# A change to a kernel

A Trainium2 kernel in raw Bass. Each change is traced through the code before it is run; then its result is given, and at the end why.

## The inputs

From the reference program:

~~~python
D_MODEL = 1024
BATCH = 1
SEQ = 256
DEPTH = 2
ATT_HEADS = 8
ATT_HEAD_DIM = 64
ATT_WIDTH = ATT_HEADS * ATT_HEAD_DIM
MOBA_BLOCK = 256
MOBA_TOPK = 3
MOBA_Q_CHUNK = 32
RET_HEADS = 4
RET_HEAD_DIM = 128
RET_WIDTH = RET_HEADS * RET_HEAD_DIM
RET_CHUNK = 128
ROPE_BASE = 10000.0
IN_PROJ_WIDTH = 3 * ATT_WIDTH + 4 * RET_WIDTH
D_FF = 2816
N_EXPERTS = 8
TOP_K = 2
EXPERT_D_FF = 2816
MOE_GROUP = 128
EPS = 1e-6
HEAD_DIM = 64
BLOCK_Q = 128
ROPE_THETA = 10000.0
GRID_W = 64
N_EVEN = (DEPTH + 1) // 2
N_ODD = DEPTH // 2
GMLP_GROUPS = 8
GMLP_GROUP_DIM = 64
GMLP_CHUNK = 128
GMLP_WIDTH = GMLP_GROUPS * GMLP_GROUP_DIM
DIFF_HEADS = 4
DIFF_D = 64
DIFF_V = 2 * DIFF_D
MLA_HEADS = 8
MLA_Q_RANK = 256
MLA_KV_RANK = 128
MLA_NOPE = 64
MLA_ROPE = 32
MLA_V = 64
GQA_Q_HEADS = 8
GQA_KV_HEADS = 2
GQA_GROUP = GQA_Q_HEADS // GQA_KV_HEADS
GQA_DIM = 64
EVEN_IN = 2 * GMLP_WIDTH + 2 * DIFF_HEADS * 2 * DIFF_D + DIFF_HEADS * DIFF_V
EVEN_OUT = GMLP_WIDTH + DIFF_HEADS * DIFF_V
def setup_inputs(seed=0):
    out = dict(first_inputs(seed))
    for name, value in second_inputs(seed + 1).items():
        if name != "x":
            out[name + "_2"] = value
    return out
def setup_inputs(seed=0):
    import zlib
    import numpy as np
    out = dict(_drawn_inputs(seed))
    spreads = {}
    factors = {'ret_out_g': 3.069,
     'ffn1_norm_2': 5.212,
     'ffn2_norm_2': 6.627,
     'ev_norm_2': 3.275,
     'ev_sgu_norm_2': 8.0,
     'ev_b_s_2': 7.55,
     'ev_q_norm_2': 8.0,
     'ev_k_norm_2': 8.0,
     'ev_lam_q1_2': 57.346,
     'ev_lam_k1_2': 56.753,
     'ev_lam_q2_2': 8.0,
     'ev_lam_k2_2': 5.119,
     'ev_sub_norm_2': 23.388,
     'od_norm_2': 8.0,
     'od_cq_norm_2': 8.0,
     'od_ckv_norm_2': 8.0,
     'od_mla_q_norm_2': 8.0,
     'od_mla_k_norm_2': 8.0,
     'od_gqa_q_norm_2': 8.0,
     'od_gqa_k_norm_2': 8.0}
    for name, (base, spread) in spreads.items():
        noise = np.random.default_rng([zlib.crc32(name.encode()), seed]).standard_normal(out[name].shape)
        drawn = base * np.exp(spread * noise) if base else spread * noise
        out[name] = __import__('jax').numpy.asarray(drawn.astype(out[name].dtype))
    for name, factor in factors.items():
        out[name] = (out[name] * factor).astype(out[name].dtype)
    return out
~~~

## The kernel

This version passes the check below. Parts that the changes do not touch are left out, as marked.

~~~python
import numpy as np
import concourse.bass as bass
import concourse.mybir as mybir
from concourse.alu_op_type import AluOpType as ALU
F32 = mybir.dt.float32
F32R = mybir.dt.float32r
BF16 = mybir.dt.bfloat16
U32 = mybir.dt.uint32
ACTF = mybir.ActivationFunctionType
AX = mybir.AxisListType
ds = bass.ds
P = 128
S = 256
NT = S // P
D = 1024
KD = D // P
FF = 2816
STEP_F = 256
STEPS = FF // STEP_F
NE = 8
SLAB = 512
RAW, SPL = 12, 6
# ... lines 23 to 37 stand in the diff
    def need(self, *marks):
        for sem, value in marks:
            if self.seen.get(sem.name, 0) < value:
                self.q.wait_ge(sem, value)
                self.seen[sem.name] = value
    def did(self, ins):
        ins.then_inc(self.sem, 1)
        self.count += 1
        return (self.sem, self.count)
    def run(self, marks, op, *args, **kw):
        self.need(*marks)
        return self.did(op(*args, **kw))
def program(nc, io, out, upto=13):
    sp, act, pe, dve = nc.sync, nc.scalar, nc.tensor, nc.vector
    SP, ACT, PE, DVE = (Engine(nc, q, n) for q, n in
                        ((sp, "sp_count"), (act, "act_count"), (pe, "pe_count"), (dve, "dve_count")))
    compute = (mybir.EngineType.Activation, mybir.EngineType.PE, mybir.EngineType.DVE)
    def sb(name, shape, dt=F32):
        return nc.alloc_sbuf_tensor(name, shape, dt)
    def over(name, shape, base, skip=0, dt=F32):
        return nc.alloc_sbuf_tensor_at(name, shape, dt, offset=base + skip)
    def sem(name):
        return nc.alloc_semaphore(name)
    raw = [sb(f"raw{i}", [P, 1024]) for i in range(RAW)]
    hi = [sb(f"hi{i}", [P, 1024], F32R) for i in range(SPL)]
    lo = [sb(f"lo{i}", [P, 1024], F32R) for i in range(SPL)]
    x = sb("x_res", [P, NT, D])
    gates = sb("gates", [P, 2, D])
    at_gates = nc.sbuf_base - 8192
    xn = sb("xn", [P, NT, D])
    at_xn = nc.sbuf_base - 8192
    aT = [sb("aT_hi", [P, KD, S], F32R), sb("aT_lo", [P, KD, S], F32R)]
    at = nc.sbuf_base
    proj = sb("proj", [P, NT, 3584])
    at_proj = at
    at = nc.sbuf_base
    qkT = sb("qkT", [P, 16, S])
    at_qkT = at
    at = nc.sbuf_base
    probs = sb("probs", [P, 2, NT * S])
    at_probs = at
    probsT = sb("probsT", [P, 2, NT * S])
    tables = sb("tables_sb", [P, sum(TABLES.values())])
    cols = sb("cols_sb", [P, P])
    rows = sb("rows", [P, sum(n for _, n in ROWS)])
    small = sb("small", [P, 256])
    gain_cols = sb("gain_cols", [P, 16])
    mod_cols = sb("mod_cols", [P, 32])
    zeros = sb("zeros", [1, SLAB], BF16)
    ones = sb("ones", [1, P])
    mod_rows = over("mod_rows", [P, 6 * D], at_proj)
    cs_wide = over("cs_wide", [P, KD, P], at_proj, 24 * 1024)
    silu_g = over("silu_g", [P, NT, STEP_F], at_proj)
    hid = over("hid", [P, NT, STEP_F], at_proj, 2048)
    hidT = [over("hidT_hi", [P, 2 * S], at_proj, 4096, F32R), over("hidT_lo", [P, 2 * S], at_proj, 6144, F32R)]
    cT = [over("cT_hi", [P, KD, P], at_qkT, 0, F32R), over("cT_lo", [P, KD, P], at_qkT, 4096, F32R)]
    vec_rows = over("vec_rows", [P, P], at_proj)
    bias_row = over("bias_row", [1, 2 * D], at_qkT, 8192)
    bias_ss2 = over("bias_ss2", [1, 2 * D], at_probs)
    rope_tmp = over("rope_tmp", [P, 2048], at_probs)
    k_full = over("k_full", [P, NT, 768], at_gates)
    probs_d = over("probs_d", [P, 4, NT * S], at_gates)
# ... lines 100 to 105 stand in the diff
    hT_full = over("hT_full", [P, KD, S], at_qkT)
    w_s = over("w_s", [P, 8, P], at_probs)
    w_sT = over("w_sT", [P, 8, P], at_probs, 4096)
    final_g = over("final_g", [P, D], at_probs)
    psum = [nc.alloc_psum_tensor(f"bank{i}", [P, 512], F32) for i in range(8)]
    col_at, n = {}, 0
    for name, k in COLUMNS:
        col_at[name] = n
        n += k
    n_cols = n
    row_at, n = {}, 0
# ... lines 117 to 123 left out
    def table(name):
        return tables[:, tab_at[name]:tab_at[name] + TABLES[name]]
    def col(name, k):
        return cols[:, col_at[name] + k:col_at[name] + k + 1]
    def row(name):
        return rows[:, row_at[name]:row_at[name] + dict(ROWS)[name]]
    ident = table("ident")
# ... lines 131 to 137 left out
    raw_full = [sem(f"raw_full{i}") for i in range(RAW)]
    hi_done, lo_done, unit_free = sem("hi_done"), sem("lo_done"), sem("unit_free")
    stage_units = [48, 36, FFN_UNITS, 48, 36, NE * FFN_UNITS, 0, FFN_UNITS, 28, FFN_UNITS, FFN_UNITS, 23, FFN_UNITS]
    total = sum(stage_units[:upto])
    st = {"load": 0, "split": 0, "use": 0, "lap": 0, "sp_lap": 0}
    def load(*parts):
        u, lap = st["load"], st["sp_lap"]
        st["load"] += 1
        slot = u % RAW
        if u >= RAW:
            sp.wait_ge(lo_done, u - RAW + 1 + 12 * lap)
        for dst, src in parts:
            sp.dma_start(dst(raw[slot]), src).then_inc(raw_full[slot], 32 // len(parts))
    def split_one():
        u, lap = st["split"], st["lap"]
        st["split"] += 1
        act.wait_ge(raw_full[u % RAW], 32 * (u // RAW + 1) + 32 * lap)
        if u >= SPL:
            act.wait_ge(unit_free, u - SPL + 1 + 12 * lap)
        act.activation(hi[u % SPL][:, :], raw[u % RAW][:, :], ACTF.Copy).then_inc(hi_done, 1)
        dve.wait_ge(hi_done, u + 1 + 12 * lap)
        dve.tensor_tensor(lo[u % SPL][:, :], raw[u % RAW][:, :], hi[u % SPL][:, :].bitcast(F32),
                          ALU.subtract).then_inc(lo_done, 1)
# ... lines 161 to 163 left out
    def unit(u, k=2, width=512):
        return [s[u % SPL][:, 0:k * width].rearrange("p (k n) -> p k n", k=k) for s in (hi, lo)]
    def passes(bank, left, right, first, last):
        for n, (a, b) in enumerate(((0, 0), (0, 1), (1, 0))):
            ins = pe.matmul(bank, left[a], right[b], start=first and n == 0, stop=last and n == 2)
        return ins
    def proj_load(w, c0, width, kd=KD):
        v = w[:, c0:c0 + width].rearrange("(k p) n -> p k n", p=P)
        for k in range(0, kd, 2):
            load((lambda r: r[:, :].rearrange("p (k n) -> p k n", k=2)[:, :, 0:width], v[:, k:k + 2, :]))
    bank_mark = [()] * 8
    def slab(width, evacuate, marks=(), kd=KD):
        u = st["use"]
        n_units = kd // 2
        split_to(u + n_units)
        for t in range(NT):
            PE.need(*bank_mark[t])
            for j in range(n_units):
                if t == 0:
                    pe.wait_ge(lo_done, u + j + 1)
                w = unit(u + j)
                for kk in range(2):
                    k = 2 * j + kk
                    if t == 0 and marks:
                        PE.need(marks[k])
                    ins = passes(psum[t][:, 0:width], [a[:, k, t * P:(t + 1) * P] for a in aT],
                                 [r[:, kk, 0:width] for r in w], k == 0, k == kd - 1)
                if t == NT - 1:
                    ins.then_inc(unit_free, 1)
            if t == 0:
                mark0 = PE.did(ins)
                bank_mark[0] = evacuate(0, psum[0][:, 0:width], mark0)
# ... lines 196 to 207 stand in the diff
            w = unit(u + j)
            for kk in range(2):
                k = 2 * j + kk
                if marks:
                    PE.need(marks[k])
                ins = passes(psum[t][:, :], [a[:, k, t * P:(t + 1) * P] for a in aT],
                             [r[:, kk, :] for r in w], k == 0, k == KD - 1)
# ... lines 215 to 257 stand in the diff
            for t in range(NT):
                for half in range(2):
                    ins = passes(psum[4 + 2 * t + half][:, :],
                                 [a[:, f * S + t * P:f * S + (t + 1) * P] for a in hidT],
                                 [r[:, half * SLAB:(half + 1) * SLAB] for r in w], False,
                                 last and f == 1)
            ins.then_inc(unit_free, 1)
    def ffn_load(gate, up, down):
        def gu(c):
            for k in range(UNITS_GU):
                load((lambda r: r[:, :].rearrange("p (k n) -> p k n", k=2)[:, :, 0:STEP_F], gate(c, 2 * k)),
                     (lambda r: r[:, :].rearrange("p (k n) -> p k n", k=2)[:, :, STEP_F:], up(c, 2 * k)))
        def dn(c):
            for f in range(2):
                load((lambda r: r[:, :], down(c, f)))
        gu(0)
        base, lap = st["load"], st["sp_lap"]
        with sp.Fori(0, (STEPS - 1) // 2) as i:
            st["sp_lap"] = lap + i
            for b in range(2):
                gu(2 * i + b + 1)
# ... lines 279 to 300 stand in the diff
            look_ahead(UNITS_D)
            pe_turn(g - 1, lap)
            hidT_split(u, g - 1, lap)
            pe_gate_up(1, u, g, lap)
            silu_mul(0, None, g, lap, weight)
            look_ahead(UNITS_GU)
            pe_down(u + UNITS_GU, g - 1, lap)
        def round_of(g, u, lap):
            for b in range(2):
                step(g + b, u + b * (UNITS_GU + UNITS_D), lap)
        pe_gate_up(0, u0, g0, lap, marks)
        silu_mul(0, None, g0, lap, weight)
        pe_gate_up(1, u0, g0, lap)
        look_ahead(UNITS_GU)
        g, u, split = g0 + 1, u0 + UNITS_GU, st["split"]
        with nc.Fori(0, looped, engines=compute) as i:
            st["lap"] = lap + i
            round_of(g, u, lap + i)
        st["lap"], st["split"] = lap, split + RAW * looped
        g, u = g + 2 * looped, u + RAW * looped
        if final:
            round_of(g, u, lap)
            g, u = g + 2, u + RAW
# ... lines 324 to 326 left out
        look_ahead(UNITS_D)
        pe_down(u, g - 1, lap)
        ffn["g"], st["use"] = g, u + UNITS_D
    x_mark = []
    mod_marks = []
    def fetch(name, *copies):
        landed = sem(name)
        ACT.need(*x_mark)
        for dst, src in copies:
            act.dma_start(dst, src).then_inc(landed, 16)
        return (landed, 16 * len(copies))
    def flat(name):
        v = io[name]
        return v.rearrange({1: "a -> a", 2: "a b -> (a b)", 3: "a b c -> (a b c)"}[len(v.shape)])
    start = fetch("small_in",
                  (tables[:, :], io["tables"]), (x[:, :, :], io["x"][0].rearrange("(t p) d -> p t d", p=P)),
                  *((vec_rows[col_at[n]:col_at[n] + k, :], flat(n).rearrange("(k p) -> k p", p=P)) for n, k in COLUMNS),
# ... lines 344 to 349 stand in the diff
    cols_in = DVE.run([m], dve.tensor_copy, cols[:, 0:n_cols], psum[3][:, 0:n_cols])
    bank_mark[3] = (cols_in,)
    x_mark[:] = [start]
    def rstd_of(ss, n, width, marks):
        v, r = tiny(width), tiny(width)
        a = DVE.run(marks, dve.tensor_scalar, v, ss, 1.0 / n, EPS, ALU.mult, ALU.add)
        b = ACT.run([a], act.activation, v, v, ACTF.Sqrt)
        return r, DVE.run([b], dve.reciprocal, r, v)
    def turn_to_aT(src, nk, marks, gain, bias=None, full=None, free=()):
        PE.need(*marks)
        for b in range(4, 8):
            PE.need(*bank_mark[b])
        done = []
        for k0 in range(0, nk, 2):
            b = 4 + k0 // 2
            ks = range(k0, min(k0 + 2, nk))
            bank = {k: psum[b][:, (k - k0) * S:(k - k0 + 1) * S] for k in ks}
            for k in ks:
                for t in range(NT):
                    ins = pe.transpose(bank[k][:, t * P:(t + 1) * P], src(t, k), ident)
            m = PE.did(ins)
            if bias is None:
                for k in ks:
                    h = ACT.run([m, *free], act.activation, aT[0][:, k, :], bank[k], ACTF.Identity, scale=gain(k))
                for k in ks:
                    done.append(DVE.run([h], dve.scalar_tensor_tensor, out=aT[1][:, k, :], in0=bank[k],
                                        scalar=gain(k), in1=aT[0][:, k, :].bitcast(F32), op0=ALU.mult,
                                        op1=ALU.subtract))
                bank_mark[b] = (done[-1],)
# ... lines 379 to 388 left out
    def normed(gain, bias=None, free=()):
# ... lines 390 to 392 left out
        r, m = rstd_of(ss, D, NT, sq)
        for t in range(NT):
            m = DVE.run([m], dve.tensor_scalar, xn[:, t, :], x[:, t, :], r[:, t:t + 1], None, ALU.mult)
        return turn_to_aT(lambda t, k: xn[:, t, k * P:(k + 1) * P], KD, [m], gain, bias,
                          hT_full if bias else None)
    def gated_add(t, half, bank, mark, gate=None, factor=1.0):
        xs = x[:, t, half * SLAB:(half + 1) * SLAB]
        if gate is None:
            x_mark[0] = DVE.run([mark, x_mark[0]], dve.scalar_tensor_tensor, out=xs, in0=bank,
                                scalar=factor, in1=xs, op0=ALU.mult, op1=ALU.add)
        else:
            tmp = xn[:, t, half * SLAB:(half + 1) * SLAB]
            a = DVE.run([mark], dve.tensor_tensor, tmp, bank,
                        gates[:, gate, half * SLAB:(half + 1) * SLAB], ALU.mult)
            x_mark[0] = DVE.run([a, x_mark[0]], dve.tensor_tensor, xs, xs, tmp, ALU.add)
        return (x_mark[0],)
    def add_ffn(mark, gate=None, factor=1.0):
        for t in range(NT):
            for half in range(2):
                b = 4 + 2 * t + half
                bank_mark[b] = gated_add(t, half, psum[b][:, :], mark, gate, factor)
        for b in range(3):
            bank_mark[b] = bank_mark[7]
    def dense_ffn(gate, up, down, marks, g=None, factor=1.0):
        final = st["use"] + FFN_UNITS == total
        ffn_load(gate, up, down)
        zero_y([m for b in range(4, 8) for m in bank_mark[b]])
# ... lines 420 to 426 stand in the diff
        return w[ds(c * STEP_F + f * P, P), :]
    mod_done = sem("mod_done")
    def conditioning(layer):
        w = io["ada_w"][layer]
        def load_round(c):
            for s in range(3):
                v = w[:, ds((3 * c + s) * SLAB, SLAB)].rearrange("(k p) n -> p k n", p=P)
                for k in range(0, KD, 2):
                    load((lambda r: r[:, :].rearrange("p (k n) -> p k n", k=2), v[:, k:k + 2, :]))
        n_rounds = 6 * D // SLAB // 3
        load_round(0)
        base, sp_lap = st["load"], st["sp_lap"]
        with sp.Fori(0, n_rounds - 1) as i:
            st["sp_lap"] = sp_lap + i
            load_round(i + 1)
        st["load"], st["sp_lap"] = base + 12 * (n_rounds - 1), sp_lap
        c8 = cols[:, col_at["c"]:col_at["c"] + KD]
        cs = tiny(KD)
        a = ACT.run([cols_in, x_mark[0]], act.activation, cs, c8, ACTF.Silu)
        a = DVE.run([a], dve.tensor_copy, cs_wide[:, :, :], cs.unsqueeze(2).to_broadcast([P, KD, P]))
        h = ACT.run([a, *bank_mark[0], *bank_mark[1]], act.activation, cT[0][:, :, :], cs_wide[:, :, :], ACTF.Copy)
        left_mark = DVE.run([h], dve.tensor_tensor, cT[1][:, :, :], cs_wide[:, :, :],
                            cT[0][:, :, :].bitcast(F32), ALU.subtract)
        ACT.need(x_mark[0])
        b_row = fetch(f"bias_in{layer}", *((dst[:, :], io["ada_b"][layer:layer + 1, D * c0:D * c1]) for dst, c0, c1 in
                      ((bias_row, 0, 2), (bias_g1, 2, 3), (bias_ss2, 3, 5), (bias_g2, 5, 6))))
        PE.need(left_mark)
        m0 = layer * 12
        def round_of(c, n, u, lap):
            for s in range(3):
                bank = psum[s]
# ... lines 458 to 460 left out
                for j in range(4):
                    pe.wait_ge(lo_done, u + 4 * s + j + 1 + 12 * lap)
# ... lines 463 to 467 left out
                    ins.then_inc(unit_free, 1)
                for _ in range(4):
                    split_one()
                act.wait_ge(unit_free, u + 4 * s + 4 + 12 * lap)
                act.activation(mod_rows[:, ds((3 * c + s) * SLAB, SLAB)], bank[:, :], ACTF.Copy).then_inc(mod_done, 1)
# ... lines 473 to 477 left out
        split = st["split"]
# ... lines 479 to 493 left out
        bank_mark[3] = (cm,)
        for b in range(4, 8):
            PE.need(*bank_mark[b])
        for g in range(2):
            for half in range(2):
                bank = psum[4 + 2 * g + half]
# ... lines 500 to 521 left out
    out_sem = sem("out_stored")
    def project(w, width, marks, kd=KD, at=0, func=None):
# ... lines 524 to 539 left out
    def project_out(w, marks, gate=None):
        for half in range(2):
# ... lines 542 to 544 left out
    def turn_heads(src, n, width, marks, at=0):
# ... lines 546 to 573 left out
    def group_norm(view, n, d, marks, gains=()):
# ... lines 575 to 585 left out
    def attention(n, width, q, k, v, scale, dst, marks, causal=False, pair=None):
# ... lines 587 to 590 left out
        turned_of, pv_of, ready = {}, {}, {}
        def scores(h):
# ... lines 593 to 622 left out
            if maps == 2:
                i = (h * 2) % len(bufs)
                w = []
                for t in range(NT):
                    j0, j1 = (t * 2) * n + h, (t * 2 + 1) * n + h
# ... lines 628 to 635 left out
        def turn(h):
            b = 2 + h % 2
            e = bufs[(h * maps) % len(bufs)]
            PE.need(*ready[h], *bank_mark[b])
            for kc in range(NT):
                for t in range(NT):
                    ins = pe.transpose(psum[b][:, kc * S + t * P:kc * S + (t + 1) * P],
                                       e[:, t * S + kc * P:t * S + (kc + 1) * P], ident)
            m = PE.did(ins)
            turned_of[h] = (m,)
            old = pv_of.get(h - 2, ())
            if causal:
                m = ACT.run([m, *old], act.activation, probsT[:, h % 2, :], psum[b][:, :], ACTF.Copy)
            else:
                m = DVE.run([m, *old], dve.tensor_copy, probsT[:, h % 2, :], psum[b][:, :])
            bank_mark[b] = (m,)
        def values(h):
            PE.need(*bank_mark[2 + h % 2])
            if h == 0:
                PE.need(*bank_mark[6], *bank_mark[7])
            for t in range(NT):
                last = t if causal else NT - 1
                for kc in range(last + 1):
                    ins = pe.matmul(psum[6 + t][:, h * width:(h + 1) * width],
                                    probsT[:, h % 2, kc * S + t * P:kc * S + (t + 1) * P], v(h, kc),
                                    start=kc == 0, stop=kc == last)
            pv_of[h] = (PE.did(ins),)
# ... lines 663 to 699 left out
        marks = normed(lambda k: gain_cols[:, k:k + 1], lambda k: mod_cols[:, k:k + 1], mod_marks)
# ... lines 701 to 749 left out
        marks = turn_to_aT(lambda t, k: xn[:, t, k * P:(k + 1) * P], KD, [*o_a, *o_r],
                           lambda k: col("att_out_g", 4 * layer + k) if k < 4 else col("ret_out_g", 4 * layer + k - 4))
        project_out(io["w_out"][layer], marks, gate=0)
    def even_mixer():
        marks = normed(lambda k: col("ev_norm_2", k))
# ... lines 755 to 786 left out
        bank_mark[2] = bank_mark[3] = (ga[-1],)
# ... lines 788 to 804 left out
        marks = turn_to_aT(lambda t, k: xn[:, t, k * P:(k + 1) * P], KD, [*ga, *o_b, sm],
                           lambda k: 1.0 if k < 4 else sub)
        project_out(io["ev_w_out_2"][0], marks)
    def odd_mixer():
        marks = normed(lambda k: col("od_norm_2", k))
# ... lines 810 to 818 left out
        for i, (c0, n) in enumerate(((CQ, 256), (CKV, 128))):
# ... lines 820 to 823 left out
        marks = turn_to_aT(lambda t, k: xn[:, t, k * P:(k + 1) * P], 3, cn,
                           lambda k: col("od_cq_norm_2", k) if k < 2 else col("od_ckv_norm_2", 0))
# ... lines 826 to 830 left out
        pe.wait_ge(lo_done, u + 1)
        kvm = []
        for i in range(4):
            half, t = i // 2, i % 2
# ... lines 835 to 840 left out
            else:
                ins.then_inc(unit_free, 1)
# ... lines 843 to 849 left out
        m2 = [*out_marks, *kvm]
# ... lines 851 to 885 left out
        marks = turn_to_aT(lambda t, k: xn[:, t, k * P:(k + 1) * P], KD, [*o_c, *o_d], lambda k: 1.0)
# ... lines 887 to 891 left out
    def route():
        rm = fetch("router_in", (router[:, :, :], io["router_w"][0].rearrange("(k p) e -> p k e", p=P)))
        marks = normed(lambda k: gain_cols[:, 8 + k:9 + k], lambda k: mod_cols[:, 16 + k:17 + k])
        PE.need(rm, *marks, *bank_mark[3])
        for t in range(NT):
            for k in range(KD):
                ins = pe.matmul(psum[3][:, t * NE:(t + 1) * NE], hT_full[:, k, t * P:(t + 1) * P],
                                router[:, k, :], start=k == 0, stop=k == KD - 1)
        m = PE.did(ins)
        for t in range(NT):
            lg, top, idx = tiny(NE), tiny(NE), tiny(NE)
            a = DVE.run([m], dve.tensor_copy, lg, psum[3][:, t * NE:(t + 1) * NE])
            b = DVE.run([a], dve.max, top, lg)
            iu = top_idx[:, :]
            b = DVE.run([b], dve.max_index, iu, top, lg)
            b = DVE.run([b], dve.tensor_copy, idx, iu)
            e, r = tiny(2), tiny(2)
            a = DVE.run([b], dve.tensor_tensor, e[:, 0:1], top[:, 1:2], top[:, 0:1], ALU.subtract)
            a = ACT.run([a], act.activation, e[:, 0:1], e[:, 0:1], ACTF.Exp)
            a = DVE.run([a], dve.tensor_scalar, e[:, 1:2], e[:, 0:1], 1.0, None, ALU.add)
            a = DVE.run([a], dve.reciprocal, r[:, 0:1], e[:, 1:2])
            a = DVE.run([a], dve.tensor_tensor, r[:, 1:2], r[:, 0:1], e[:, 0:1], ALU.mult)
            w = [tiny(NE), tiny(NE)]
            for i in range(2):
                a = DVE.run([a, b], dve.tensor_scalar, w[i], table("iota8"), idx[:, i:i + 1], r[:, i:i + 1],
# ... lines 917 to 923 stand in the diff
        base, sp_lap = st["load"], st["sp_lap"]
        with sp.Fori(0, NE // 2) as q:
            st["sp_lap"] = sp_lap + pair_rounds * q
            for z in range(2):
                ffn_load(*(lambda c, k, w=w: w[ds(q, 1), z, k * P:(k + 2) * P, ds(c * STEP_F, STEP_F)]
# ... lines 929 to 945 stand in the diff
        sq = [ACT.run([x_mark[0]], act.activation, xn[:, t, :], x[:, t, :], ACTF.Square,
                      accum_out=ss[:, t:t + 1]) for t in range(NT)]
        r, m = rstd_of(ss, D, NT, sq)
        for t in range(NT):
            x_mark[0] = DVE.run([m, fm], dve.scalar_tensor_tensor, out=x[:, t, :], in0=x[:, t, :],
                                scalar=r[:, t:t + 1], in1=final_g[:, :], op0=ALU.mult, op1=ALU.mult)
    def ffn_2(name, layer):
        marks = normed(lambda k: col(f"{name}_norm_2", 8 * layer + k))
        gu, dn = io[f"{name}_w_gu_2"][layer], io[f"{name}_w_down_2"][layer]
        dense_ffn(lambda c, k: cols_of(gu, c, k), lambda c, k: cols_of(gu, c, k, FF),
                  lambda c, f: rows_of(dn, c, f), marks, factor=0.5)
    def block_1_ffn():
        marks = normed(lambda k: gain_cols[:, 8 + k:9 + k], lambda k: mod_cols[:, 16 + k:17 + k])
# ... lines 959 to 966 left out
    assert st["use"] == st["load"] == st["split"] == total, (st, total)
    store_x()
def tables_of_shapes():
    f = np.float32
    pos = np.arange(S)
    out = {"ident": np.eye(P, dtype=f)}
    causal = np.where(pos[None, :] <= pos[:, None], 0.0, -1e30).astype(f)
    out["causal"] = causal.reshape(NT, P, S).transpose(1, 0, 2)
    gamma = np.log(1.0 - 2.0 ** (-5.0 - np.arange(4, dtype=np.float64)))
    diff = pos[None, :] - np.arange(P)[:, None]
    out["decay"] = (np.where(diff >= 0, np.exp(np.maximum(diff, 0)[None] * gamma[:, None, None]), 0.0)
                    * P ** -0.5).astype(f).transpose(1, 0, 2)
    def angles(p, dim):
        inv = f(10000.0) ** (-np.arange(dim // 2, dtype=f) / f(dim // 2))
        ang = p.astype(f)[:, None] * inv.astype(f)[None, :]
        return [g(ang).astype(f).reshape(NT, P, dim // 2).transpose(1, 0, 2) for g in (np.cos, np.sin)]
    for name, dim in (("ret", 128), ("diff", 64), ("mla", 32)):
        out[name + "_cos"], out[name + "_sin"] = angles(pos, dim)
    row_angle, col_angle = angles(pos // 64, 32), angles(pos % 64, 32)
# ... lines 986 to 991 stand in the diff
    from concourse.bass_utils import run_bass_kernel_spmd
    nc = bacc.Bacc("TRN2", target_bir_lowering=False, num_devices=1)
    arrays = {name: np.ascontiguousarray(a) for name, a in inputs.items()}
    arrays["tables"] = tables_of_shapes()
    io = {name: nc.dram_tensor(name, a.shape, mybir.dt.from_np(a.dtype), kind="ExternalInput").ap()
          for name, a in arrays.items()}
    out = nc.dram_tensor("out", (1, S, D), F32, kind="ExternalOutput").ap()
    program(nc, io, out)
    result = run_bass_kernel_spmd(nc, [arrays], core_ids=[0])
    return result.results[0]["out"]
~~~

## The check

Each version is built for the chip and then run in the instruction-level simulator with its race detector on. The run must end, and the outputs must be finite and agree with the reference within bounds. A version can fail by a data race, a semaphore race, a deadlock, NaN or inf, wrong values, a read of memory that it has not written, or a refusal by the build. The simulator fills memory that was never written with NaN and refuses most reads of bytes that still belong to an earlier tile.

## Change 1, to the kernel above

~~~diff
--- before.py
+++ after.py
@@ -23,15 +23,30 @@
 UNITS_GU, UNITS_D = 4, 2
 FFN_UNITS = STEPS * (UNITS_GU + UNITS_D)
 EPS = 1e-6
+SLOTS = P
 TABLES = {"ident": P, "causal": NT * S, "decay": 4 * S, "ret_cos": NT * 64, "ret_sin": NT * 64,
           "diff_cos": NT * 32, "diff_sin": NT * 32, "mla_cos": NT * 16, "mla_sin": NT * 16,
-          "gqa_cos": NT * 32, "gqa_sin": NT * 32, "iota8": NE}
+          "gqa_cos": NT * 32, "gqa_sin": NT * 32, "iota8": NE,
+          "iota": P, "before": P}
 COLUMNS = [("norm_mix_g", 16), ("norm_ffn_g", 16), ("ffn1_norm_2", 16), ("ffn2_norm_2", 16),
            ("ev_norm_2", 8), ("od_norm_2", 8), ("c", 8), ("att_out_g", 8), ("ret_out_g", 8),
            ("ev_b_s_2", 8), ("ev_sub_norm_2", 1), ("od_cq_norm_2", 2), ("od_ckv_norm_2", 1)]
 ROWS = [("ev_q_norm_2", 64), ("ev_k_norm_2", 64), ("ev_sgu_norm_2", 512), ("od_mla_q_norm_2", 96),
         ("od_mla_k_norm_2", 96), ("od_gqa_q_norm_2", 64), ("od_gqa_k_norm_2", 64),
         ("ev_lam_q1_2", 64), ("ev_lam_k1_2", 64), ("ev_lam_q2_2", 64), ("ev_lam_k2_2", 64)]
+class Rounds:
+    def __init__(self, nc, queue, name, per_round):
+        self.q, self.sem, self.per_round, self.count, self.round = queue, nc.alloc_semaphore(name), per_round, 0, 0
+    def need(self, *marks):
+        for sem, value in marks:
+            self.q.wait_ge(sem, value)
+    def run(self, marks, op, *args, **kw):
+        self.need(*marks)
+        return self.did(op(*args, **kw))
+    def did(self, ins):
+        ins.then_inc(self.sem, 1)
+        self.count += 1
+        return (self.sem, self.count + self.per_round * self.round)
 class Engine:
     def __init__(self, nc, queue, name):
         self.q, self.sem, self.count, self.seen = queue, nc.alloc_semaphore(name), 0, {}
@@ -100,6 +115,19 @@
     gq_pairs = over("gq_pairs", [P, NT, 4, P], at_gates)
     expert_w = sb("expert_w", [P, 2 * NE])
     top_idx = sb("top_idx", [P, 8], U32)
+    xn_split = [over("xn_hi", [P, NT, D], at_proj, 8192, F32R), over("xn_lo", [P, NT, D], at_proj, 16384, F32R)]
+    onehot = over("onehot", [P, 2, NT, P], at_proj, 24576, F32R)
+    onehotT = over("onehotT", [P, 2 * NT * P], at_proj, 26624, F32R)
+    x_full = over("x_full", [P, KD, P], at_probs, 4096)
+    ysum = over("ysum", [P, NT, D], at_qkT)
+    y_split = [over("y_hi", [P, D], at_qkT, 8192, F32R), over("y_lo", [P, D], at_qkT, 12288, F32R)]
+    ones_sq = sb("ones_sq", [P, P])
+    picked = sb("picked", [P, 2 * NE])
+    slot_of = sb("slot_of", [P, 2 * NE])
+    busiest = sb("busiest", [P, 1])
+    busiest_i = sb("busiest_i", [P, 1], mybir.dt.int32)
+    pair_w = sb("pair_w", [P, 2 * NT])
+    slot_w = sb("slot_w", [P, 2])
     bias_g1 = over("bias_g1", [1, D], at_xn + 8192)
     bias_g2 = over("bias_g2", [1, D], at_xn)
     router = over("router_sb", [P, KD, NE], at_probs)
@@ -196,12 +224,15 @@
                 st["use"] += n_units
                 split_to(u + n_units + 4)
         bank_mark[1] = evacuate(1, psum[1][:, 0:width], (unit_free, u + n_units))
-    gu_done, silu_done, hid_done = sem("gu_done"), sem("silu_done"), sem("hid_done")
-    turned, hidT_hi_done, hidT_lo_done = sem("turned"), sem("hidT_hi_done"), sem("hidT_lo_done")
-    ffn = {"g": 0}
+    class Events:
+        def __init__(self, name):
+            self.gu, self.silu, self.hid = sem(name + "_gu"), sem(name + "_silu"), sem(name + "_hid")
+            self.turned, self.hi, self.lo = sem(name + "_turned"), sem(name + "_hidT_hi"), sem(name + "_hidT_lo")
+    ev_dense, ev_all, ev_slots = Events("dense"), Events("all_tokens"), Events("slots")
+    ffn = {"g": 0, "ev": ev_dense}
     def pe_gate_up(t, u, g, lap, marks=()):
         if g > 0:
-            pe.wait_ge(hid_done, 2 * (g - 1) + t + 1 + 4 * lap)
+            pe.wait_ge(ffn["ev"].hid, 2 * (g - 1) + t + 1 + 4 * lap)
         for j in range(UNITS_GU):
             if t == 0:
                 pe.wait_ge(lo_done, u + j + 1 + 12 * lap)
@@ -215,43 +246,43 @@
             if t == 1:
                 ins.then_inc(unit_free, 1)
         if t == 0:
-            ins.then_inc(gu_done, 1)
+            ins.then_inc(ffn["ev"].gu, 1)
     def silu_mul(t, u_end, g, lap, weight):
         if t == 0:
-            act.wait_ge(gu_done, g + 1 + 2 * lap)
+            act.wait_ge(ffn["ev"].gu, g + 1 + 2 * lap)
         else:
             act.wait_ge(unit_free, u_end + 12 * lap)
         if g > 0:
-            act.wait_ge(hid_done, 2 * (g - 1) + t + 1 + 4 * lap)
-        act.activation(silu_g[:, t, :], psum[t][:, 0:STEP_F], ACTF.Silu).then_inc(silu_done, 1)
-        dve.wait_ge(silu_done, 2 * g + t + 1 + 4 * lap)
+            act.wait_ge(ffn["ev"].hid, 2 * (g - 1) + t + 1 + 4 * lap)
+        act.activation(silu_g[:, t, :], psum[t][:, 0:STEP_F], ACTF.Silu).then_inc(ffn["ev"].silu, 1)
+        dve.wait_ge(ffn["ev"].silu, 2 * g + t + 1 + 4 * lap)
         if g > 0:
-            dve.wait_ge(turned, g + 2 * lap)
+            dve.wait_ge(ffn["ev"].turned, g + 2 * lap)
         up = psum[t][:, STEP_F:2 * STEP_F]
         if weight is None:
             ins = dve.tensor_tensor(hid[:, t, :], silu_g[:, t, :], up, ALU.mult)
         else:
             ins = dve.scalar_tensor_tensor(out=hid[:, t, :], in0=silu_g[:, t, :], scalar=weight(t),
                                            in1=up, op0=ALU.mult, op1=ALU.mult)
-        ins.then_inc(hid_done, 1)
+        ins.then_inc(ffn["ev"].hid, 1)
     def pe_turn(g, lap):
-        pe.wait_ge(hid_done, 2 * g + 2 + 4 * lap)
+        pe.wait_ge(ffn["ev"].hid, 2 * g + 2 + 4 * lap)
         if g > 0:
-            pe.wait_ge(hidT_lo_done, g + 2 * lap)
+            pe.wait_ge(ffn["ev"].lo, g + 2 * lap)
         for f in range(2):
             for t in range(NT):
                 ins = pe.transpose(psum[2][:, f * S + t * P:f * S + (t + 1) * P],
                                    hid[:, t, f * P:(f + 1) * P], ident)
-        ins.then_inc(turned, 1)
+        ins.then_inc(ffn["ev"].turned, 1)
     def hidT_split(u_before, g, lap):
-        act.wait_ge(turned, g + 1 + 2 * lap)
+        act.wait_ge(ffn["ev"].turned, g + 1 + 2 * lap)
         act.wait_ge(unit_free, u_before + 12 * lap)
-        act.activation(hidT[0][:, :], psum[2][:, :], ACTF.Copy).then_inc(hidT_hi_done, 1)
-        dve.wait_ge(hidT_hi_done, g + 1 + 2 * lap)
+        act.activation(hidT[0][:, :], psum[2][:, :], ACTF.Copy).then_inc(ffn["ev"].hi, 1)
+        dve.wait_ge(ffn["ev"].hi, g + 1 + 2 * lap)
         dve.tensor_tensor(hidT[1][:, :], psum[2][:, :], hidT[0][:, :].bitcast(F32),
-                          ALU.subtract).then_inc(hidT_lo_done, 1)
+                          ALU.subtract).then_inc(ffn["ev"].lo, 1)
     def pe_down(u, g, lap, last=False):
-        pe.wait_ge(hidT_lo_done, g + 1 + 2 * lap)
+        pe.wait_ge(ffn["ev"].lo, g + 1 + 2 * lap)
         for f in range(2):
             pe.wait_ge(lo_done, u + f + 1 + 12 * lap)
             w = [s[(u + f) % SPL] for s in (hi, lo)]
@@ -279,22 +310,23 @@
                 dn(2 * i + b)
         st["load"], st["sp_lap"] = base + 12 * ((STEPS - 1) // 2), lap
         dn(STEPS - 1)
-    def zero_y(marks):
-        PE.need(*marks)
-        for b in range(4, 8):
+    def look_ahead(n):
+        for _ in range(n):
+            if st["split"] < total:
+                split_one()
+    def zero_y(marks, banks=range(4, 8)):
+        for mark in marks:
+            pe.wait_ge(*mark)
+        for b in banks:
             pe.matmul(psum[b][:, :], zeros[:, 0:P], zeros[:, :], start=True, stop=False)
-    def close_y():
-        for b in range(4, 8):
+    def close_y(counter, banks=range(4, 8)):
+        for b in banks:
             ins = pe.matmul(psum[b][:, :], zeros[:, 0:P], zeros[:, :], start=False, stop=True)
-        return PE.did(ins)
+        return counter.did(ins)
     def ffn_steps(marks=(), weight=None, final=False):
         g0, u0, lap = ffn["g"], st["use"], st["lap"]
         rounds = (STEPS - 1) // 2
         looped = rounds - 1 if final else rounds
-        def look_ahead(n):
-            for _ in range(n):
-                if st["split"] < total:
-                    split_one()
         def step(g, u, lap):
             pe_gate_up(0, u, g, lap)
             silu_mul(1, u, g - 1, lap, weight)
@@ -344,6 +376,7 @@
                   *((rows[:, row_at[n]:row_at[n] + k], flat(n).rearrange("(a n) -> a n", a=1).to_broadcast([P, k]))
                     for n, k in ROWS))
     z = DVE.did(dve.memset(zeros[:, :], 0.0))
+    DVE.did(dve.memset(ones_sq[:, :], 1.0))
     o = DVE.did(dve.memset(ones[:, :], 1.0))
     PE.need(z, o, start)
     m = PE.did(pe.transpose(psum[3][:, 0:n_cols], vec_rows[0:n_cols, :], ident[0:n_cols, 0:n_cols]))
@@ -420,7 +453,7 @@
         for b in range(3):
             PE.need(*bank_mark[b])
         ffn_steps(marks, final=final)
-        add_ffn(close_y(), g, factor)
+        add_ffn(close_y(PE), g, factor)
     def cols_of(w, c, k, c0=0):
         return w[k * P:(k + 2) * P, ds(c * STEP_F + c0, STEP_F)].rearrange("(k p) n -> p k n", p=P)
     def rows_of(w, c, f):
@@ -917,7 +950,21 @@
                             ALU.is_equal, ALU.mult)
             wt = DVE.run([a], dve.tensor_tensor, expert_w[:, t:2 * NE:2], w[0], w[1], ALU.add)
         bank_mark[3] = (a,)
-        return [*marks, wt]
+        a = DVE.run([wt], dve.tensor_scalar, picked[:, :], expert_w[:, :], 0.0, None, ALU.is_gt)
+        PE.need(a)
+        for c0, terms in ((16, (("before", 0),)), (24, ((None, 0), ("before", 1))), (32, ((None, 0), (None, 1)))):
+            for n, (left, t) in enumerate(terms):
+                ins = pe.matmul(psum[3][:, c0:c0 + NE], table(left) if left else ones_sq[:, :],
+                                picked[:, t:2 * NE:2], start=n == 0, stop=n == len(terms) - 1)
+        m = PE.did(ins)
+        for t in range(NT):
+            DVE.run([m], dve.scalar_tensor_tensor, out=slot_of[:, t:2 * NE:2], in0=psum[3][:, 16 + 8 * t:24 + 8 * t],
+                    scalar=1.0, in1=picked[:, t:2 * NE:2], op0=ALU.add, op1=ALU.mult)
+        a = DVE.run([m], dve.reduce_max, busiest[:, :], psum[3][:, 32:32 + NE], axis=AX.X)
+        bank_mark[3] = (a,)
+        b = DVE.run([a], dve.tensor_scalar, slot_of[:, :], slot_of[:, :], 1.0, None, ALU.subtract)
+        b = DVE.run([b], dve.tensor_copy, busiest_i[:, :], busiest[:, :])
+        return [*marks, wt, b]
     def moe(marks):
         gate, up, down = (io[n][0].rearrange("(q z) r c -> q z r c", z=2) for n in ("moe_w_gate", "moe_w_up", "moe_w_down"))
         pair_rounds = 2 * FFN_UNITS // RAW
@@ -929,17 +976,210 @@
                            .rearrange("a (k p) n -> p (a k) n", p=P) for w in (gate, up)),
                          lambda c, f: down[ds(q, 1), z, ds(c * STEP_F + f * P, P), :].rearrange("a p n -> p (a n)"))
         st["load"], st["sp_lap"] = base + NE * FFN_UNITS, sp_lap
-        zero_y([m for b in range(8) for m in bank_mark[b]])
-        PE.need(*marks)
-        DVE.need(*marks)
-        g, u, split = ffn["g"], st["use"], st["split"]
+        marks = [*marks, *(m for b in range(8) for m in bank_mark[b])]
+        for e in (PE, ACT, DVE):
+            e.need(*marks)
+        most = nc.values_load(busiest_i[0:1, 0:1], engines=compute, min_val=0, max_val=S)
+        before = dict(st)
+        with nc.If(most > SLOTS):
+            experts_on_all_tokens(pair_rounds)
+        after = dict(st)
+        st.update(before)
+        with nc.Else():
+            experts_on_slots(pair_rounds)
+        assert st == after
+        ffn["ev"] = ev_dense
+        for b in range(8):
+            bank_mark[b] = ()
+        for t in range(NT):
+            a = DVE.run([], dve.tensor_tensor, xn[:, t, :], ysum[:, t, :], gates[:, 1, :], ALU.mult)
+            x_mark[0] = DVE.run([a, x_mark[0]], dve.tensor_tensor, x[:, t, :], x[:, t, :], xn[:, t, :], ALU.add)
+        for b in range(8):
+            bank_mark[b] = (x_mark[0],)
+    def experts_on_all_tokens(pair_rounds):
+        g0, ffn["g"], ffn["ev"] = ffn["g"], 0, ev_all
+        u, split = st["use"], st["split"]
+        pe_end, dve_end = Rounds(nc, pe, "all_pe_end", 1), Rounds(nc, dve, "all_dve_end", 4)
+        zero_y([])
         with nc.Fori(0, NE // 2, engines=compute) as q:
             for z in range(2):
                 st["lap"] = pair_rounds * q
                 ffn_steps(weight=lambda t: expert_w[:, ds(4 * q + 2 * z + t, 1)])
         st["lap"], st["split"], st["use"] = 0, split + NE * FFN_UNITS, u + NE * FFN_UNITS
-        ffn["g"] = g + NE * STEPS
-        add_ffn(close_y(), 1)
+        ffn["g"] = g0
+        m = close_y(pe_end)
+        for t in range(NT):
+            for half in range(2):
+                m2 = dve_end.run([m], dve.tensor_copy, ysum[:, t, half * SLAB:(half + 1) * SLAB],
+                                 psum[4 + 2 * t + half][:, :])
+        dve_end.need(m2)
+    def experts_on_slots(pair_rounds):
+        ev = ev_slots
+        R = {"act": Rounds(nc, act, "slots_act", 2 + 2 * (KD + 2)), "pe": Rounds(nc, pe, "slots_pe", 3 + 2 * (1 + NT)),
+             "dve": Rounds(nc, dve, "slots_dve", 1 + 2 * NT + 2 * (2 * KD + 2 + 2 * NT))}
+        A, B, V = R["act"], R["pe"], R["dve"]
+        once = Rounds(nc, act, "slots_xn_hi", 1), Rounds(nc, dve, "slots_xn_lo", 2)
+        h = once[0].run([], act.activation, xn_split[0][:, :, :], xn[:, :, :], ACTF.Copy)
+        m = once[1].run([h], dve.tensor_tensor, xn_split[1][:, :, :], xn[:, :, :],
+                        xn_split[0][:, :, :].bitcast(F32), ALU.subtract)
+        zero = once[1].run([], dve.memset, ysum[:, :, :], 0.0)
+        pe.wait_ge(*m)
+        dve.wait_ge(*zero)
+        def gate_up(j0, u, g, lap, z):
+            if j0 == 0 and g > 1:
+                pe.wait_ge(ev.hid, g - 1 + 2 * lap)
+            for j in (j0, j0 + 1):
+                pe.wait_ge(lo_done, u + j + 1 + 12 * lap)
+                w = unit(u + j)
+                for kk in range(2):
+                    k = 2 * j + kk
+                    ins = passes(psum[g % 2][:, :], [a[:, k, z * P:(z + 1) * P] for a in aT],
+                                 [r[:, kk, :] for r in w], k == 0, k == KD - 1)
+                ins.then_inc(unit_free, 1)
+        def hidden(u_end, g, lap):
+            act.wait_ge(unit_free, u_end + 12 * lap)
+            if g > 1:
+                act.wait_ge(ev.hid, g - 1 + 2 * lap)
+            act.activation(silu_g[:, g % 2, :], psum[g % 2][:, 0:STEP_F], ACTF.Silu).then_inc(ev.silu, 1)
+            dve.wait_ge(ev.silu, g + 1 + 2 * lap)
+            if g > 1:
+                dve.wait_ge(ev.turned, g - 1 + 2 * lap)
+            dve.tensor_tensor(hid[:, g % 2, :], silu_g[:, g % 2, :], psum[g % 2][:, STEP_F:], ALU.mult)\
+               .then_inc(ev.hid, 1)
+        def turn(g, lap):
+            pe.wait_ge(ev.hid, g + 1 + 2 * lap)
+            if g > 0:
+                pe.wait_ge(ev.lo, g + 2 * lap)
+            for f in range(2):
+                ins = pe.transpose(psum[2][:, f * P:(f + 1) * P], hid[:, g % 2, f * P:(f + 1) * P], ident)
+            ins.then_inc(ev.turned, 1)
+        def turned_split(u_before, g, lap):
+            act.wait_ge(ev.turned, g + 1 + 2 * lap)
+            act.wait_ge(unit_free, u_before + 12 * lap)
+            act.activation(hidT[0][:, 0:S], psum[2][:, 0:S], ACTF.Copy).then_inc(ev.hi, 1)
+            dve.wait_ge(ev.hi, g + 1 + 2 * lap)
+            dve.tensor_tensor(hidT[1][:, 0:S], psum[2][:, 0:S], hidT[0][:, 0:S].bitcast(F32),
+                              ALU.subtract).then_inc(ev.lo, 1)
+        def down(u, g, lap):
+            pe.wait_ge(ev.lo, g + 1 + 2 * lap)
+            for f in range(2):
+                pe.wait_ge(lo_done, u + f + 1 + 12 * lap)
+                for half in range(2):
+                    ins = passes(psum[4 + half][:, :], [a[:, f * P:(f + 1) * P] for a in hidT],
+                                 [s[(u + f) % SPL][:, half * SLAB:(half + 1) * SLAB] for s in (hi, lo)], False, False)
+                ins.then_inc(unit_free, 1)
+        def gather(q, dve_before):
+            w4 = V.run([], dve.tensor_copy, pair_w[:, :], expert_w[:, ds(4 * q, 4)])
+            for z in range(2):
+                for t in range(NT):
+                    oh = V.run([], dve.tensor_scalar, onehot[:, z, t, :], table("iota"),
+                               slot_of[:, ds(4 * q + 2 * z + t, 1)], None, ALU.is_equal)
+            B.need(w4, oh)
+            banks = {0: (6, 7), 1: (4, 5)}
+            got = {}
+            for z in range(2):
+                for k in range(KD):
+                    bank = psum[banks[z][k // 4]][:, (k % 4) * P:(k % 4 + 1) * P]
+                    for n, (t, part) in enumerate(((0, 0), (0, 1), (1, 0), (1, 1))):
+                        ins = pe.matmul(bank, xn_split[part][:, t, k * P:(k + 1) * P], onehot[:, z, t, :],
+                                        start=n == 0, stop=n == 3)
+                got[z] = B.did(ins)
+            for z in range(2):
+                for t in range(NT):
+                    pe.transpose(psum[3][:, (2 * z + t) * P:(2 * z + t + 1) * P], onehot[:, z, t, :].bitcast(F32), ident)
+            for z in range(2):
+                for t in range(NT):
+                    ins = pe.matmul(psum[2][:, z:z + 1], onehot[:, z, t, :].bitcast(F32),
+                                    pair_w[:, 2 * z + t:2 * z + t + 1], start=t == 0, stop=t == 1)
+            wm = B.did(ins)
+            ready = {}
+            for z in range(2):
+                A.need(got[z])
+                V.need(got[z])
+                for k in range(KD):
+                    bank = psum[banks[z][k // 4]][:, (k % 4) * P:(k % 4 + 1) * P]
+                    f = V.run([], dve.tensor_scalar, x_full[:, k, :], bank, gain_cols[:, 8 + k:9 + k],
+                              mod_cols[:, 16 + k:17 + k], ALU.mult, ALU.add)
+                    h = A.run([f], act.activation, aT[0][:, k, z * P:(z + 1) * P], x_full[:, k, :], ACTF.Copy)
+                    ready[z] = V.run([h], dve.tensor_tensor, aT[1][:, k, z * P:(z + 1) * P], x_full[:, k, :],
+                                     aT[0][:, k, z * P:(z + 1) * P].bitcast(F32), ALU.subtract)
+                if z == 0:
+                    t1 = A.run([wm], act.activation, onehotT[:, :], psum[3][:, :], ACTF.Copy)
+                    t2 = A.run([wm], act.activation, slot_w[:, :], psum[2][:, 0:2], ACTF.Copy)
+            return ready, t1, t2
+        def give_back(z, y_mark, t_marks):
+            A.need(y_mark)
+            for half in range(2):
+                h = A.run([], act.activation, y_split[0][:, half * SLAB:(half + 1) * SLAB], psum[4 + half][:, :],
+                          ACTF.Identity, scale=slot_w[:, z:z + 1])
+                l = V.run([h], dve.scalar_tensor_tensor, out=y_split[1][:, half * SLAB:(half + 1) * SLAB],
+                          in0=psum[4 + half][:, :], scalar=slot_w[:, z:z + 1],
+                          in1=y_split[0][:, half * SLAB:(half + 1) * SLAB].bitcast(F32), op0=ALU.mult, op1=ALU.subtract)
+            def products():
+                B.need(l)
+                for t in range(NT):
+                    for half in range(2):
+                        bank = psum[(6 + half) if t == 0 else (3, 7)[half]] if False else psum[6 + half]
+                        if t == 1 and half == 0:
+                            B.need(*added)
+                        for part in range(2):
+                            ins = pe.matmul(bank[:, :], onehotT[:, (2 * z + t) * P:(2 * z + t + 1) * P],
+                                            y_split[part][:, half * SLAB:(half + 1) * SLAB], start=part == 0, stop=part == 1)
+                    m = B.did(ins)
+                    added = []
+                    for half in range(2):
+                        ys = ysum[:, t, half * SLAB:(half + 1) * SLAB]
+                        added.append(V.run([m], dve.tensor_tensor, ys, ys, psum[6 + half][:, :], ALU.add))
+                return added[-1]
+            return l, products
+        u, split = st["use"], st["split"]
+        with nc.Fori(0, NE // 2, engines=compute) as q:
+            for r in R.values():
+                r.count, r.round = 0, q
+            lap = pair_rounds * q
+            st["lap"] = lap
+            ready, t1, t2 = gather(q, None)
+            pending = None
+            for z in range(2):
+                g, un = STEPS * z, u + FFN_UNITS * z
+                B.need(ready[z])
+                gate_up(0, un, g, lap, z)
+                gate_up(2, un, g, lap, z)
+                look_ahead(UNITS_GU)
+                if pending:
+                    last = pending[1]()
+                    zero_y([pending[0]], (4, 5))
+                else:
+                    zero_y([ready[1], t1, t2], (4, 5))
+                g, un = g + 1, un + UNITS_GU
+                here = st["split"]
+                with nc.Fori(0, (STEPS - 1) // 2, engines=compute) as i:
+                    for b in range(2):
+                        gg, uu, ll = g + b, un + 6 * b, lap + i
+                        st["lap"] = ll
+                        gate_up(0, uu, gg, ll, z)
+                        hidden(uu, gg - 1, ll)
+                        turn(gg - 1, ll)
+                        look_ahead(UNITS_D)
+                        turned_split(uu, gg - 1, ll)
+                        gate_up(2, uu, gg, ll, z)
+                        look_ahead(UNITS_GU)
+                        down(uu + UNITS_GU, gg - 1, ll)
+                st["lap"], st["split"] = lap, here + RAW * (STEPS - 1) // 2
+                g, un = g + STEPS - 1, un + 6 * (STEPS - 1)
+                hidden(un, g - 1, lap)
+                turn(g - 1, lap)
+                turned_split(un, g - 1, lap)
+                look_ahead(UNITS_D)
+                down(un, g - 1, lap)
+                pending = give_back(z, close_y(B, (4, 5)), (t1, t2))
+            last = pending[1]()
+            B.need(last)
+            A.need(last)
+            V.need(last)
+            for r in R.values():
+                assert r.count == r.per_round, (r.sem.name, r.count)
+        st["lap"], st["split"], st["use"] = 0, split + NE * FFN_UNITS, u + NE * FFN_UNITS
     def final_norm():
         fm = fetch("final_g_in", (final_g[:, :], io["final_norm_g"].rearrange("(a n) -> a n", a=1).to_broadcast([P, D])))
         ss = tiny(NT)
@@ -986,6 +1226,8 @@
     for i, n in enumerate(("gqa_cos", "gqa_sin")):
         out[n] = np.concatenate([row_angle[i], col_angle[i]], axis=2)
     out["iota8"] = np.tile(np.arange(NE, dtype=f), (P, 1))
+    out["iota"] = np.tile(np.arange(P, dtype=f), (P, 1))
+    out["before"] = np.triu(np.ones((P, P), f), 1)
     return np.concatenate([np.ascontiguousarray(out[n]).reshape(P, -1) for n in TABLES], axis=1).astype(f)
 def kernel(**inputs):
     import concourse.bacc as bacc
~~~

### Trace

1. The hunks, in order.
   - Constants: `SLOTS = 128`; tables `iota` and `before`, 128 columns each; class `Rounds`, a per-round counter.
   - Buffers: overlays on `proj` (`xn_split`, `onehot`, `onehotT`), `probsT` (`x_full`) and `qkT` (`ysum`, `y_split`), plus seven small tensors.
   - FFN semaphores move into `Events`, one set each for dense, all-token and slot use.
   - `look_ahead` is hoisted; `zero_y` and `close_y` take banks and a counter.
   - `ones_sq` memset; `add_ffn(close_y(PE), ...)`.
   - `route`: counts in bank 3 columns 16 to 39, `slot_of`, `busiest_i`.
   - `moe`: a run-time branch, `experts_on_all_tokens` or `experts_on_slots`, then `ysum` into `x`.
   - Host tables.

2. Space. `proj` is 2*3584*4 = 28672 bytes. The overlays end at 8192+8192 = 16384, 24576, 26624 and 28672, so they fit exactly. In `qkT` (16384), `ysum` ends at 8192 and `y_split` at 12288 and 16384. `x_full` fills `probsT`.
   Printed allocations: rings 98304; x, gates, xn 24576; aT 16384; proj 28672; qkT 16384; probs and probsT 8192; tables 1992*4 = 7968; cols 512; rows 4864; small 1024; the two column sets 192; zeros 1024; ones 512; expert_w and top_idx 96. That is 208704. New tensors: 512+64+64+4+4+16+8 = 672, giving 209376 before padding, against about 208 KiB = 212992. It fits by some 3.5 KB; omitted lines 117 to 123 could hold an allocation.

3. Route arithmetic. `before` is strictly upper triangular, so column j sums rows i < j, the rank among earlier tokens. For t=1, `ones_sq` adds the first half's total. `(rank + 1) * picked - 1` gives the slot, or -1. Index `t:2*NE:2` makes column 2e+t, which `4*q + 2*z + t` reads with e = 2q+z. Three start groups share bank 3, but each finishes before the next starts, so cleared bits harm nothing. `PE.need(a)` comes after the DVE reads of the old columns. `b` waits for `a`, issued after both `slot_of` writes. The register load follows `e.need(*marks)`, which includes `b`, on all three engines.

4. Do the two branches leave shared counters equal? Each unit increments `unit_free` once: `gate_up` once per j, `down` once per f. One expert uses 4+60+2 = 66 units in loader order. At slot entry the split lead is presumed 4, as in the old code. After the first `look_ahead(4)`, split is un+4. A body consumes six and splits 2+4. The tail leaves u+70 = u+66+4. Two experts are 132 = 12*11, matching `pair_rounds = 11`, and `RAW * (STEPS - 1)//2` is 60. Both branches set `st` alike, so the assertion holds.

5. Can the splitter block? In a body, `look_ahead(2)` splits uu+4 and uu+5, needing `unit_free` uu-1 and uu, already freed. The next four need uu+1 to uu+4; `gate_up(2, ...)` provides the last using units already split. `down` then needs `lo_done` uu+6, just supplied. The z=1 opening uses four units split earlier, and its products wait for `l`, ahead of the new splits on DVE. No cycle appears.

6. `Rounds` totals. ACT: 16+2+4 = 22, declared 2+20. PE: 3+2*3 = 9, declared 9. DVE: 1+4+32+4+8 = 49, declared 5+44. Offsets by q are therefore exact.

7. Do trace-time tests such as `if g > 1` drop a needed wait when the same body runs at i = 1? Body i=1, b=0 is real step 3 but has g=1, so `gate_up` has no `ev.hid` wait before overwriting bank 1 of step 1. The preceding body executed `turn(1)`, where PE waited for `ev.hid` to cover step 1. ACT's next silu waits on `unit_free` after that turn, and DVE waits on the silu. For `turn` without its `ev.lo` wait, the previous `down` already waited for it. In the all-token branch, g=0 at q=1 is covered likewise: the last `pe_turn` waited for both hid marks and `pe_down` for lo. The Trainium skill's tensor engine page says matmuls complete in program order, which these chains use.

8. Gather. `onehot` and `pair_w` are ready through `B.need(w4, oh)`; `xn_split` through `pe.wait_ge(*m)`. z=0 uses banks 6 and 7, z=1 banks 4 and 5, weights bank 2, transposes all 512 columns of bank 3. Column groups within a bank run to completion one by one; the Trainium skill's PSUM page says a start clears bits, not data. `x_full[:, k, :]` goes DVE to ACT to DVE, with `h` waiting for `f` and the subtraction for `h`, so same-engine read-after-write is guarded too. `B.need(ready[0])` frees 6 and 7; `zero_y([ready[1], t1, t2], (4, 5))` covers the other reads, including bank 2 before `turn` overwrites it.

9. Empty slots hold zero in the gather, become finite biases in `x_full`, and receive zero `slot_w`. Their returned rows are zero.

10. Give-back. `y_mark` follows both closing matmuls. `l` waits for ACT's `h` per half, so ACT and DVE never read one bank together. Could z=1 overwrite `y_split` during z=0 products? Its `h` waits for a `close_y` issued after those products. Could t=1 overwrite banks 6 and 7 during additions? `B.need(*added)` stands first. z=1's t=0 writes wait for its `l`, later on DVE than the z=0 additions; the PSUM page describes that queue as strict FIFO. `zero_y([pending[0]])` protects 4 and 5.

11. Round boundary: `last` is waited on by PE, ACT and DVE, so reused `onehot`, `onehotT`, `aT`, `slot_w` and banks are free. The `ysum` accumulation crosses the same wait; within a round, z=1 additions depend on PE work after `l`, which follows the z=0 additions. The `ysum` zero fill over `hT_full` follows the router matmuls' mark.

12. Operands are legal: `is_equal` writes F32R for F32R matmuls, transposes and weights use an F32 bitcast against F32, and each DVE instruction has at most one PSUM tensor. After the branch, DVE alone reads `ysum`, having waited at either branch's end, and all banks receive the final `x_mark`. How `nc.If` chooses its engines is not shown; its condition is loaded on precisely the compute engines.

13. No fault survived. The riskiest new access is PE reusing banks 2, 4 and 5 after the gather, closed by `zero_y([ready[1], t1, t2], (4, 5))`; across rounds, `B.need(last)` closes the rest. Residual doubt lies in unseen control-flow builder behaviour and omitted lines. The forecast is a pass.

Verdict before the run: it passes the check (chance of passing: 77 in 100).

### Result

The version passed the check.

## Why change 1 passed

A near version failed with a data race:

~~~text
PsumBankConflict: PSUM bank conflict (core 0): Activation READ(bank0) and the earlier PE WRITE(bank0) both use PSUM bank 0, partitions 0-31, and nothing orders them: the earlier instruction is PE instruction #2869 and engine Activation is only synchronized with PE instructions through #2858.
Prior Instruction I-7055 :  PE Matmult out=[dt.float32@bank0_set:[[512, 128], [1, 512]]] in=[dt.float32r@lo1_set+512:[[1024, 128], [1, 512]], dt.float32r@aT_hi_set+768:[[2048, 128], [1, 128]]] start_tensor_calc=False stop_tensor_calc=False tile_size=(128, 128) tile_position=(0, 0) 
[cut]
~~~

From that version to this one:

~~~diff
--- before.py
+++ after.py
@@ -1090,5 +1090,5 @@
             for z in range(2):
                 for t in range(NT):
-                    ins = pe.matmul(psum[0][:, z:z + 1], onehot[:, z, t, :].bitcast(F32),
+                    ins = pe.matmul(psum[2][:, z:z + 1], onehot[:, z, t, :].bitcast(F32),
                                     pair_w[:, 2 * z + t:2 * z + t + 1], start=t == 0, stop=t == 1)
             wm = B.did(ins)
@@ -1106,5 +1106,5 @@
                 if z == 0:
                     t1 = A.run([wm], act.activation, onehotT[:, :], psum[3][:, :], ACTF.Copy)
-                    t2 = A.run([wm], act.activation, slot_w[:, :], psum[0][:, 0:2], ACTF.Copy)
+                    t2 = A.run([wm], act.activation, slot_w[:, :], psum[2][:, 0:2], ACTF.Copy)
             return ready, t1, t2
         def give_back(z, y_mark, t_marks):
@@ -1151,5 +1151,5 @@
                     zero_y([pending[0]], (4, 5))
                 else:
-                    zero_y([ready[1]], (4, 5))
+                    zero_y([ready[1], t1, t2], (4, 5))
                 g, un = g + 1, un + UNITS_GU
                 here = st["split"]
~~~

The fragile place is the read-out of the slot weights. `t2` reads them from PSUM on ACT, while PE moves on after `B.need(ready[z])`, which for z=0 waits only for the aT columns. ACT issues `t1` and `t2` after those copies, so `gate_up(0, un, g, lap, z)` with g=0 may write bank 0 before `t2` has read.

The near version kept the weights in `psum[0]`. The message's PE write has stationary `aT_hi_set+768` (k=3, z=0) and moving `lo1_set+512`, which is the second pass of k=3 in that opening gate_up: the 11th matmul, and 2869 - 2858 = 11. So ACT's last known PE point, #2858, is likely `wm`. The reader is likely `t2`, since the message is cut before naming it.

Here the weights sit in `psum[2]`. The opening gate_up does not touch that bank; its next PE write is `turn`, in the inner loop, behind `zero_y([ready[1], t1, t2], (4, 5))`. That wait alone would not have saved bank 0, because it stands after the opening gate_up.

The deciding rule, from the message and the Trainium skill's PSUM page, is that two engines on one bank and quadrant must be ordered.

On a chip. No chip run of this version is shown, and a pass in the simulator leaves that open.

The trace in hindsight. Step 8 decided it: "including bank 2 before `turn` overwrites it" is the order that holds, and step 13 names the same line. It did not note that the opening gate_up runs before that wait, so bank 0 would have been unsafe.

Step 2 is false: "tables 1992*4 = 7968". The widths sum to 2504, or 10016 bytes, so the listed total is 211424 and the margin to about 212,800 is about 1,400 bytes, not "some 3.5 KB".

The result settles the build doubts: space, and the `nc.If` form that step 12 left open. Step 4's lead of 4 rested on left-out lines; `assert st == after` does not test it, because both branches set the split count outright from its value at entry. Which branch the simulated inputs took is not printed. If the near version's reader is `t2`, its message points to the slot branch, and `experts_on_all_tokens` is then not shown to have run.

To carry over. When a small PSUM result is parked in a bank that the next phase also uses, check that the wait before that bank's first overwrite covers the result's reader, not merely an earlier mark from the same phase.
